# A change to a kernel

A Trainium2 kernel in raw Bass. Each change is traced through the code before it is run; then its result is given, and at the end why.

## The inputs

From the reference program:

~~~python
D_MODEL = 1024
BATCH = 1
SEQ = 512
DEPTH = 1
CHUNK = 64
N_PREV_CHUNKS = 8
BAND_CHUNKS = N_PREV_CHUNKS + 1
N_HEADS = 16
HEAD_DIM = 64
D_ATTN = N_HEADS * HEAD_DIM
D_CONV = D_MODEL
CONV_WIDTH = 3
MAX_REL = 256
D_FF = 4 * D_MODEL
N_BRANCHES = 2
EPS = 1e-6
NEG_INF = -1e30
Q_BLOCK = 128
SB_WIDTH = D_MODEL // 2
SB_HEAD_DIM = 64
SB_HEADS = SB_WIDTH // SB_HEAD_DIM
ML_WIDTH = D_MODEL - SB_WIDTH
ML_HEADS = 4
ML_HEAD_DIM = ML_WIDTH // ML_HEADS
MIX_WIDTH = SB_WIDTH + ML_WIDTH
CONV_WIDTH_2 = 4
IN_SIZES = (SB_WIDTH, SB_WIDTH, SB_WIDTH, 2 * ML_WIDTH, ML_WIDTH, ML_WIDTH, ML_HEADS, ML_HEADS)
IN_WIDTH = 3 * SB_WIDTH + 4 * ML_WIDTH + 2 * ML_HEADS
PEER_HEADS = 8
PEER_NKEYS = 128
PEER_EXPERTS = PEER_NKEYS * PEER_NKEYS
PEER_TOPK = 16
PEER_QDIM = 256
PEER_HALF = PEER_QDIM // 2
PEER_TOKEN_BLOCK = 128
N_MOD = 6
_drawn_inputs = setup_inputs
def setup_inputs(seed=0):
    out = dict(first_inputs(seed))
    for name, value in second_inputs(seed + 1).items():
        if name != "x":
            out[name + "_2"] = value
    return out
def setup_inputs(seed=0):
    import zlib
    import numpy as np
    out = dict(_drawn_inputs(seed))
    spreads = {}
    factors = {'q_norm_g': 7.044,
     'k_norm_g': 8.0,
     'conv_b': 3.798,
     'b_gate': 7.142,
     'g_norm1_2': 7.891,
     'b_igate_2': 64.0,
     'b_fgate_2': 3.47,
     'g_q_sb_2': 8.0,
     'g_k_sb_2': 8.0,
     'g_out_sb_2': 45.507,
     'g_out_ml_2': 29.055,
     'g_norm2_2': 12.988}
    for name, (base, spread) in spreads.items():
        noise = np.random.default_rng([zlib.crc32(name.encode()), seed]).standard_normal(out[name].shape)
        drawn = base * np.exp(spread * noise) if base else spread * noise
        out[name] = __import__('jax').numpy.asarray(drawn.astype(out[name].dtype))
    for name, factor in factors.items():
        out[name] = (out[name] * factor).astype(out[name].dtype)
    return out
~~~

## The kernel

This version passes the check below. Parts that the changes do not touch are left out, as marked.

~~~python
from contextlib import ExitStack
import concourse.bass as bass
from concourse import mybir
F32 = mybir.dt.float32
U32 = mybir.dt.uint32
ACT = mybir.ActivationFunctionType
ALU = mybir.AluOpType
AX = mybir.AxisListType
S, D, P = 512, 1024, 128
T, HALVES, TT = 256, 2, 2
KT = D // P
EPS = 1e-6
# ... lines 13 to 16 left out
NML, HDML = 4, 128
SBW = NH2 * HD2
# ... lines 19 to 23 left out
LAX = {"skip_group_check": True}
COLS = {}
# ... lines 26 to 32 left out
(CG, XC, BG, GC, GA, CP, Q1, K1, V1, AP_, WO, UP, DN, ADA, Q2, K2, V2, VM, QKM, OM, WO2, PQ) = range(22)
COUNT = {CG: 4, XC: 4, BG: 4, GC: 4, GA: 4, CP: 4, Q1: 4, K1: 4, V1: 4, AP_: 4, WO: 4, UP: 16, DN: 16, ADA: 24,
         Q2: 2, K2: 2, V2: 2, VM: 2, QKM: 4, OM: 2, WO2: 4, PQ: 8}
WHERE = {CG: ("w_in", 4096), XC: ("w_in", 5120), BG: ("w_in", 3072), Q1: ("w_in", 0), K1: ("w_in", 1024),
# ... lines 37 to 58 left out
ADA_EARLY, ADA_FIRST = 18, 6
def evacuates(n):
    _, kind, i = SEQ[n]
# ... lines 62 to 106 left out
BUF, TIMES, BEFORE = {}, {}, {}
# ... lines 108 to 119 left out
    _, kind, i = SEQ[n]
    return 8 * FILL1.index(kind) + 2 * i + t
def build(nc, a, out):
    ctx = ExitStack()
    with ctx:
        def sb(name, shape, dt=F32):
            return ctx.enter_context(nc.sbuf_tensor(name, shape, dt))
        def sem(name):
            return ctx.enter_context(nc.semaphore(name))
# ... lines 129 to 132 left out
        ident = sb("ident", [P, P])
        ones_d = sb("ones_d", [P, P])
        half_sel = sb("half_sel", [P, 70])
        ml_sel = sb("ml_sel", [P, 67])
        spread = sb("spread", [P, 8, HD1])
# ... lines 138 to 140 left out
        after = sb("after", [P, P])
# ... lines 142 to 144 left out
        scr = sb("scr", [P, 4, T])
        rstd = sb("rstd", [P, T])
        spare = sb("spare", [P, 4, T])
        toep = sb("toep", [P, 2, 512])
        hroot = sb("hroot", [P, T])
# ... lines 150 to 156 left out
        w_if = sb("w_if", [P, KT, 2 * NML])
# ... lines 158 to 178 left out
        PS = ctx.enter_context(nc.psum_tensor("PS", [P, 8, 512], F32))
        PSF = PS[:, :, :].rearrange("p b n -> p (b n)")
# ... lines 181 to 188 left out
        X = [units(0, 8), units(64, 8)]
        GA_ = [units(64, 8), units(0, 8)]
        H = units(8, 8)
        PROB = rows_of(72, 4, 512)
# ... lines 193 to 199 left out
        QS, KS, VS, VL, KM, QM = units(16, 4), units(20, 4), rows_of(24, TT, SBW), rows_of(28, TT, SBW), units(32, 4), units(36, 4)
        KS0, VS0, VL0, KM0 = units(40, 4), rows_of(44, TT, SBW), rows_of(48, TT, SBW), units(52, 4)
        OMT = units(56, 4)
        QKR = rows_of(72, 8, T + 3)
        SBB = [(60, 64, 67.5, 72, 75.5), (60, 0, 3.5, 72, 75.5)]
        def mixed(m):
            return QS[:, m, :] if m < 4 else H[:, m - 4, :]
        QUERY = units(16, 8)
# ... lines 208 to 215 left out
        UV = [uv0[:, r, :] for r in range(NUV0)] + [ringf[:, r * 2 * D:(r + 1) * 2 * D] for r in range(NRING)]
# ... lines 217 to 219 left out
        PROBT = [scr, spare]
# ... lines 221 to 225 left out
        def sb_bufs(hf):
            n = ncausal(hf)
            neg, z0, z1, a0, a1 = (flat(u, n) for u in SBB[hf])
            return neg, [z0, z1], [a0, a1, scr[:, :, :].rearrange("p a t -> p (a t)")[:, 0:n]]
# ... lines 230 to 233 left out
        def col(name, k=0):
            return par[:, COLS[name] + k:COLS[name] + k + 1]
# ... lines 236 to 241 left out
        sq_done, ms_done, rt_done, rr_done, hb_done, hn_done = (sem(n) for n in (
            "sq_done", "ms_done", "rt_done", "rr_done", "hb_done", "hn_done"))
# ... lines 244 to 257 left out
        ml_qk, ml_bc, ml_arg, ml_exp, ml_em, ml_p, ml_mm, ml_abs, ml_max, ml_rec, ml_y, mixed_gain = (sem(n) for n in (
            "ml_qk", "ml_bc", "ml_arg", "ml_exp", "ml_em", "ml_p", "ml_mm", "ml_abs", "ml_max", "ml_rec", "ml_y",
            "mixed_gain"))
# ... lines 261 to 268 left out
            eng.wait_ge(tile_done, 2 * PE_BLOCK[n] + t + 1)
        def evac_wait(eng, n, t):
            eng.wait_ge(evac[LANE[n][t]], LANE_NO[n][t] + 1)
        def out_tile(n, t):
# ... lines 273 to 278 stand in the diff
            elif on_pe(e):
                eng.wait_ge(moe_mm, PE_NO[e] + 1)
            else:
                eng.wait_ge(acc_done, e + 1 - PE_NO[e])
        block = ctx.enter_context(nc.Block())
        @block.sync
        def _(sp):
            def toeplitz(hf, h):
# ... lines 287 to 291 left out
                src = a["rel_pad"].tensor
                sp.dma_start(toep[0:64, h % 2, 64:w], bass.AP(src, h * 640 + 64, [[1, 64], [1, w - 64]]))\
                    .then_inc(toep_loaded[h % 2], 16)
                sp.dma_start(toep[64:128, h % 2, 0:w], bass.AP(src, h * 640 + 64, [[1, 64], [1, w]]))\
# ... lines 296 to 312 left out
            for n in range(NB):
                hf, kind, i = SEQ[n]
                if (hf, kind, i) == (0, XC, 0):
                    sp.dma_start(w_if[:, :, :], a["w_if"].rearrange("p (k g) -> p k g", g=2 * NML)).then_inc(w_if_loaded, 16)
# ... lines 317 to 333 left out
                if (hf, kind, i) == (0, PQ, 0):
# ... lines 335 to 337 left out
                    sp.wait_ge(hn_done, 24)
                    sp.dma_start(kv_dram, flat(20, 16 * T)).then_inc(kv_stored, 16)
                if (kind, i) == (PQ, 0):
                    sp.wait_ge(mixed_gain, 4 * (hf + 1))
# ... lines 342 to 348 left out
        def _(gp):
            gp.memset(ones_d[:, :], 1.0 / D).then_inc(consts, 1)
            gp.memset(epsc[:, :], EPS).then_inc(consts, 1)
            gp.memset(half_sel[:, :], 0.0).then_inc(consts, 1)
            gp.memset(ml_sel[:, :], 0.0).then_inc(consts, 1)
            gp.memset(spread[:, :, :], 0.0).then_inc(consts, 1)
            gp.memset(ident[:, :], 0.0).then_inc(consts, 1)
# ... lines 356 to 360 left out
            gp.memset(half_sel[0:64, 6:7], 1.0 / HD1).then_inc(consts, 1)
            gp.memset(half_sel[64:128, 7:8], 1.0 / HD1).then_inc(consts, 1)
            gp.wait_ge(consts, 12)
            gp.memset(ml_sel[:, 3:4], 1.0 / HDML).then_inc(consts, 1)
# ... lines 365 to 405 left out
        def _(pe):
            def expert_steps():
                yield
                for g in range(1, NG + 1):
                    for s in range(*GROUPS[g - 1]):
                        if on_pe(s):
# ... lines 412 to 418 left out
                            for j in range(2):
                                mm = pe.matmul(PS[:, 6 + j, :], diag[:, n % 4, :], UV[BUF[s]][:, D + 512 * j:D + 512 * j + 512],
                                               start=begins, stop=ends, **LAX)
                            mm.then_inc(moe_mm, 1)
                    yield
            experts_pe = expert_steps()
            def weights_block(n, moving, token_major=False, first=True, last=True, fresh=None, single=False, steps=True):
                pe.wait_ge(w_loaded[n % NRING], 16 * (n // NRING + 1))
                for t in range(2):
                    if first and LANE_NO[n][t]:
                        pe.wait_ge(evac[LANE[n][t]], LANE_NO[n][t])
                    for k in range(KT):
# ... lines 431 to 434 left out
                        if token_major:
                            mm = pe.matmul(out_tile(n, t), mv[:, t * P:(t + 1) * P], w,
                                           start=first and k == 0, stop=last and k == KT - 1)
                        else:
                            mm = pe.matmul(out_tile(n, t), w[:, t * P:(t + 1) * P], mv,
# ... lines 440 to 442 left out
                    mm.then_inc(tile_done, 1)
# ... lines 444 to 453 left out
            def h(k):
                return H[:, k, :]
            def rms(a_):
                for k in range(KT):
# ... lines 458 to 491 stand in the diff
                for t in range(2):
                    evac_wait(pe, NO[hf, V1, 2], t)
                    evac_wait(pe, NO[hf, V1, 3], t)
                for i in range(4):
                    for t in range(2):
                        evac_wait(pe, NO[hf, BG, i], t)
                pe.wait_ge(hn_done, 32 * hf + 16)
                def scores(*items):
# ... lines 500 to 502 left out
                    for own in range(1 - hf, 2):
                        for i in items:
# ... lines 505 to 507 left out
                            if own:
                                pe.matmul(PS[:, i % 3, T * hf:T * hf + w], q, k_[o:o + HD1, hd // 2, 0:w],
                                          start=hf == 0, stop=True, **LAX).then_inc(s_mm, 1)
                            else:
                                pe.matmul(PS[:, i % 3, 0:T], q, K[0][o:o + HD1, hd // 2, :], start=True, stop=True, **LAX)
                def transposes(i):
# ... lines 514 to 517 left out
                    for kt in range(qt + 1):
                        mm = pe.transpose(PS[:, 3 + i % 2, kt * P:(kt + 1) * P], PROB[:, i % 4, kt * P:(kt + 1) * P],
                                          ident[:, :])
                    mm.then_inc(p_xpose, 1)
                def values(pair):
# ... lines 523 to 526 left out
                    for kt in range(n_kt):
                        vv = V[0][:, kt, :] if hf and kt < 2 else v[:, kt - 2 * hf, :]
                        c0 = P if kt == 2 * hf + 1 else 0
                        for odd in range(2):
                            hd, o = 2 * pair + odd, HD1 * odd
                            mm = pe.matmul(PS[o:o + HD1, 5, c0:T], vv[:, hd * HD1:(hd + 1) * HD1], PROBT[odd][:, kt, c0:T],
                                           start=kt == 0, stop=kt == n_kt - 1, **LAX)
                            if kt == n_kt - 1:
                                mm.then_inc(pv_mm, 1)
# ... lines 536 to 557 left out
            def stick_breaking(hf):
                _, _, ab = sb_bufs(hf)
                base, nkt, R0 = NH2 * hf, 2 * hf + 2, 1024
                def logits(c):
# ... lines 562 to 564 left out
                    for kt in range(nkt):
                        at, qs = causal(hf, kt)
                        k_ = KS0[o:o + HD2, c // 2, kt * P:(kt + 1) * P] if hf and kt < 2 else \
                            KS[o:o + HD2, c // 2, (kt - 2 * hf) * P:(kt - 2 * hf + 1) * P]
                        mm = pe.matmul(PSF[:, at], k_, QS[o:o + HD2, c // 2, qs], start=kt % 2 == 0, stop=True, **LAX)
                    mm.then_inc(z_mm, 1)
                def sums(c):
# ... lines 572 to 575 left out
                    for kt in range(nkt):
                        at, qs = causal(hf, kt)
                        mm = pe.matmul(PSF[:, R0 + at.start:R0 + at.stop], tri[:, :], a_[:, at],
                                       start=kt % 2 == 0, stop=True, **LAX)
                        for k2 in range(kt + 1, nkt):
                            at2, qs2 = causal(hf, k2)
                            mm = pe.matmul(PSF[:, R0 + at.start + qs2.start - qs.start:R0 + at.stop], ones_1[:, 0:P],
                                           a_[:, at2], start=False, stop=True, **LAX)
                    mm.then_inc(r_mm, 1)
                def values(c):
# ... lines 586 to 589 left out
                    for kt in range(nkt):
                        at, qs = causal(hf, kt)
                        vv = VS0[:, kt, :] if hf and kt < 2 else VS[:, kt - 2 * hf, :]
                        mm = pe.matmul(PS[o:o + HD2, 4 + pair % 2, qs],
                                       vv[:, c * HD2:(c + 1) * HD2], ab[c % 3][:, at],
                                       start=kt == 0, stop=kt == nkt - 1, **LAX)
                    mm.then_inc(y_mm, 1)
# ... lines 597 to 609 left out
            def mlstm(hf):
                _, _, ab = sb_bufs(hf)
                base, nkt = NML * hf, 2 * hf + 2
# ... lines 613 to 615 left out
                def scores(e):
# ... lines 617 to 619 left out
                    sel = ident[0:NML, e:e + 1].broadcast_to([NML, P])
                    pe.matmul(PS[:, 2, 0:T], sel, row_c, start=True, stop=True)
                    pe.matmul(PS[:, 3, 0:T], sel, row_f, start=True, stop=True).then_inc(ml_bc, 1)
# ... lines 623 to 626 left out
                    for kt in range(nkt):
                        at, qs = causal(hf, kt)
                        k_ = KM0[:, e, kt * P:(kt + 1) * P] if hf and kt < 2 else \
                            KM[:, e, (kt - 2 * hf) * P:(kt - 2 * hf + 1) * P]
                        mm = pe.matmul(PSF[:, at], k_, QM[:, e, qs], start=kt % 2 == 0, stop=True, **LAX)
                    mm.then_inc(ml_qk, 1)
                def values(e):
# ... lines 634 to 636 left out
                    for kt in range(nkt):
                        at, qs = causal(hf, kt)
                        vv = VL0[:, kt, :] if hf and kt < 2 else VL[:, kt - 2 * hf, :]
                        pe.matmul(PS[:, 4 + e % 2, qs], vv[:, e * HDML:(e + 1) * HDML], ab[e % 2][:, at],
                                  start=kt == 0, stop=kt == nkt - 1, **LAX)
                    for kt in range(nkt):
                        at, qs = causal(hf, kt)
                        mm = pe.matmul(PS[:, 4 + e % 2, T + qs.start:2 * T], ones_1[:, 0:P], ab[e % 2][:, at],
                                       start=kt == 0, stop=kt == nkt - 1, **LAX)
                    mm.then_inc(ml_mm, 1)
                scores(0)
                for e in range(NML):
                    if e + 1 < NML:
                        scores(e + 1)
                    values(e)
                pe.wait_ge(ml_y, NML * (hf + 1))
# ... lines 653 to 673 stand in the diff
                attention(hf)
                plain(hf, AP_, lambda k: Q[:, k, :])
                pe.wait_ge(merged_done, 8 * (hf + 1))
                plain(hf, WO, lambda k: GCM[:, k, :])
                def modulation(i):
                    pe.wait_ge(ada_acc, KT * (i + 1))
                    for t in range(2):
                        pe.matmul(PS[:, 5, 2 * i + t:2 * i + t + 1], ada_sums[:, i, t * P:(t + 1) * P], ones_1[:, 0:1],
# ... lines 682 to 700 left out
                    pe.wait_ge(mod_done, 1)
                    for i in range(ADA_EARLY, COUNT[ADA]):
                        modulation(i)
                plain(hf, QKM, h, fresh=KT * (4 * hf + 2))
                m = 0
# ... lines 706 to 728 stand in the diff
                        evac_wait(pe, NO[hf, V2, i], t)
                if hf:
                    pe.wait_ge(kv_loaded, 16)
                pe.wait_ge(gate_row, 8 * hf + 2)
                stick_breaking(hf)
                pe.wait_ge(z_in, NH2 * (hf + 1))
                pe.wait_ge(gate_row, 8 * hf + 8)
                for kt in range(TT):
                    mm = pe.transpose(PS[:, 0, kt * NML:(kt + 1) * NML], row_b[:, kt * P:(kt + 1) * P], ident[0:NML, 0:NML])
                mm.then_inc(b_xpose, 1)
                for i in range(2):
                    for t in range(2):
# ... lines 741 to 750 stand in the diff
                rms(4 * hf + 3)
                pe.wait_ge(sub_loaded, 16 * (hf + 1))
                def side_scores(m):
                    evac_wait(pe, NO[hf, PQ, m // 2], m % 2)
                    if m >= 2:
                        pe.wait_ge(sc_done, 16 * hf + m - 1)
                    for tt in range(TT):
                        mm = pe.matmul(PS[:, 4 + m % 2, tt * P:(tt + 1) * P], QUERY[:, m % 8, tt * P:(tt + 1) * P],
                                       SUBT[:, m, :], start=True, stop=True, **LAX)
                    mm.then_inc(sc_mm, 1)
# ... lines 761 to 775 left out
                for g in range(8):
                    src, tt, part = H if g < 4 else X[hf], g % 4 // 2, g % 2
                    if g >= 2:
                        pe.wait_ge(tok_copy, 10 * hf + g - 1)
                    for j in range(4):
                        mm = pe.transpose(PS[:, 4 + g % 2, j * P:(j + 1) * P],
                                          src[:, 4 * part + j, tt * P:(tt + 1) * P], ident[:, :])
                    mm.then_inc(tok_xpose, 1)
                if hf == 0:
                    for g in range(2):
                        pe.wait_ge(tok_copy, 7 + g)
                        for j in range(4):
                            k = 40 + 4 * g + j
                            mm = pe.matmul(PS[:, 4 + g, j * P:(j + 1) * P], mod[:, k:k + 1].broadcast_to([P, P]),
                                           ident[:, :], start=True, stop=True, **LAX)
                        mm.then_inc(tok_xpose, 1)
# ... lines 792 to 798 left out
        def _(act):
# ... lines 800 to 839 left out
            def rms_squares(a_, src, ready):
                ready_for(ACT.Sqrt)
                for k in range(KT):
# ... lines 843 to 845 left out
                    act.activation(scr[:, k % 4, :], src[:, k, :], ACT.Square).then_inc(rms_sq, 1)
# ... lines 847 to 865 left out
            def head_root(hf, which):
                at = 32 * hf + 8 * which
# ... lines 868 to 940 left out
            def half(hf):
# ... lines 942 to 957 left out
                for i in range(16):
                    n = NO[hf, UP, i]
                    for t in range(2):
# ... lines 961 to 964 left out
                        act.activation(u, u, ACT.Square).then_inc(relu_sq, 1)
# ... lines 966 to 994 left out
                act.activation(row_a, row_a, ACT.Ln, bias=ones_1[0:NML, 0:1]).then_inc(gate_act, 1)
# ... lines 996 to 998 left out
                act.wait_ge(ms_done, 32 * hf + 24)
# ... lines 1000 to 1011 left out
                for c in range(NH2):
# ... lines 1013 to 1019 left out
                    dst = VL[:, t, BW * i:BW * i + BW] if kind == VM else OMT[:, 2 * i + t, :]
# ... lines 1021 to 1023 left out
                    elif hf:
                        owe(1)
                    settle()
                for j in range(4):
                    evac_wait(act, NO[hf, OM, j // 2], j % 2)
                    act.activation(OMT[:, j, :], OMT[:, j, :], ACT.Tanh, scale=0.5).then_inc(om_tanh, 1)
                nkt, mb = 2 * hf + 2, NML * hf
                act.wait_ge(y_mm, NH2 * (hf + 1))
                def ml_exps(e):
# ... lines 1033 to 1035 left out
                    act.activation(scr[:, e % 2, :], PS[:, 3, 0:T], ACT.Exp, scale=-1.0).then_inc(ml_em, 1)
# ... lines 1037 to 1039 left out
                for e in range(NML):
                    if e + 1 < NML:
                        ml_exps(e + 1)
                    act.wait_ge(ml_mm, mb + e + 1)
                    if e >= 2:
                        act.wait_ge(ml_y, mb + e - 1)
# ... lines 1046 to 1055 stand in the diff
                def score_copy(m):
                    act.wait_ge(sc_mm, 16 * hf + m + 1)
                    act.activation(SCORES.rearrange("p (t m) n -> p t m n", m=16)[:, :, m, :],
                                   PS[:, 4 + m % 2, 0:T].rearrange("p (t n) -> p t n", n=NK),
                                   ACT.Copy).then_inc(sc_done, 1)
# ... lines 1061 to 1079 left out
                for g in range(8 if hf else 10):
# ... lines 1081 to 1085 left out
                    act.activation(dst, PS[:, 4 + g % 2, :], ACT.Copy).then_inc(tok_copy, 1)
# ... lines 1087 to 1100 left out
        def _(dve):
            square = [P, TOPK, TOPK]
            def routing(item):
# ... lines 1104 to 1108 left out
                dve.tensor_tensor(cand.rearrange("p (i j) -> p i j", j=TOPK), side_v[0].unsqueeze(2).broadcast_to(square),
                                  side_v[1].unsqueeze(1).broadcast_to(square), ALU.add).then_inc(cand_done, 1)
# ... lines 1111 to 1127 left out
                dve.tensor_tensor(oh, pos[:, :, :].rearrange("p s k -> p (s k)").unsqueeze(2).broadcast_to([P, 32, 16]),
                                  iota16[:, :].unsqueeze(1).broadcast_to([P, 32, 16]), ALU.is_equal).then_inc(picked, 1)
                dve.wait_ge(picked, 5 * item + 3)
                keys = lists_i[:, 32 * it:32 * it + 32].rearrange("p (s i) -> p s i", s=2)
                dve.tensor_tensor(oh4, oh4, keys.unsqueeze(2).broadcast_to([P, 2, TOPK, 16]), ALU.mult).then_inc(picked, 1)
# ... lines 1133 to 1135 left out
                dve.scalar_tensor_tensor(experts[:, 16 * it:16 * it + 16], picks[:, 0, :], float(NK), picks[:, 1, :],
                                         ALU.mult, ALU.add).then_inc(routed, 1)
# ... lines 1138 to 1164 left out
            def accumulate(g):
                dve.wait_ge(coef_done, g + 1)
                for s in range(*GROUPS[g]):
                    if not on_pe(s):
# ... lines 1169 to 1172 left out
                        if n == (s // NSLOT) * NSLOT - PE_NO[s // NSLOT * NSLOT]:
                            dve.tensor_scalar(acc[:, :], v, c, None, ALU.mult).then_inc(acc_done, 1)
                        else:
                            dve.wait_ge(acc_done, n)
                            dve.scalar_tensor_tensor(acc[:, :], v, c, acc[:, :], ALU.mult, ALU.add).then_inc(acc_done, 1)
            def finish(t):
# ... lines 1179 to 1187 left out
                dve.tensor_tensor(acc[:, :], acc[:, :], gate2[:, :], ALU.mult).then_inc(fin_a, 1 if shared else 2)
# ... lines 1189 to 1224 left out
            def rms_scale(a_, src, gain):
                dve.wait_ge(rms_rec, a_ + 1)
                for k in range(KT):
                    dve.scalar_tensor_tensor(H[:, k, :], src[:, k, :], gain(k), rstd[:, :], ALU.mult, ALU.mult)\
                        .then_inc(h_done, 1)
            def rms_modulate(a_, g, src):
                n0 = KT * (2 * (a_ // 4) + g)
                dve.wait_ge(rms_rec, a_ + 1)
                for k in range(KT):
                    dve.scalar_tensor_tensor(H[:, k, :], src[:, k, :], gs[:, g, k:k + 1], rstd[:, :],
                                             ALU.mult, ALU.mult).then_inc(h_pre, 1)
                    dve.wait_ge(h_pre, n0 + k + 1)
                    dve.tensor_scalar(H[:, k, :], H[:, k, :], mod[:, 24 * g + k:24 * g + k + 1], None, ALU.add)\
                        .then_inc(h_done, 1)
# ... lines 1239 to 1247 stand in the diff
                base = 2 * NH1 * hf
                def biased(i):
                    hd, qt = divmod(i, TT)
                    w = (2 * hf + qt + 1) * P
# ... lines 1252 to 1255 left out
                    dve.scalar_tensor_tensor(PROB[:, i % 4, 0:w], PS[:, i % 3, 0:w], HD1 ** -0.5,
                                             toep[:, hd % 2, w - 1::-1], ALU.mult, ALU.add).then_inc(s_biased, 1)
# ... lines 1258 to 1267 left out
                def y_copy(pair):
                    dve.wait_ge(pv_mm, NH1 * hf + 2 * pair + 2)
                    dve.tensor_copy(Q[:, pair, :], PS[:, 5, 0:T]).then_inc(y_done, 1)
                def fill_tile(j):
                    kind, i, t = FILL1[j // 8], j % 8 // 2, j % 2
                    n = NO[hf, kind, i]
                    if kind == CP:
                        tile_wait(dve, n, t)
                        evac_wait(dve, NO[hf, GC, i], t)
                        dve.scalar_tensor_tensor(GCM[:, j % 8, :], GCM[:, j % 8, :], 1.0, out_tile(n, t),
                                                 ALU.add, ALU.mult).then_inc(evac_sem(n, t), 1)
                biased(0)
                biased(1)
                for i in range(N_ITEMS + 1):
# ... lines 1282 to 1289 left out
                    for j in filled(i):
                        if j % 2:
                            tick(hf, FILL1[j // 8], j % 8 // 2)
                        elif hf and j in MORE:
                            next(experts_dve)
                y_copy(7)
            def half(hf):
# ... lines 1297 to 1300 left out
                def modulation(kind):
                    for _, i in zip(range(N_ADA[kind]), ada):
                        n, ac = NO[0, ADA, i], ada_sums[:, i, :]
                        dve.wait_ge(w_loaded[n % NRING], 16 * (n // NRING + 1))
                        dve.tensor_scalar(ac, ring[:, n % NRING, 0, :], silu_c[:, 0:1], None, ALU.mult).then_inc(ada_acc, 1)
                        for k in range(1, KT):
                            dve.wait_ge(ada_acc, KT * i + k)
                            dve.scalar_tensor_tensor(ac, ring[:, n % NRING, k, :], silu_c[:, k:k + 1], ac, ALU.mult, ALU.add)\
                                .then_inc(ada_acc, 1)
                def mod_part(g):
                    c0, c1 = ((0, 2 * ADA_EARLY), (2 * ADA_EARLY, 48))[g]
                    dve.wait_ge(ada_mm, c1)
                    dve.tensor_tensor(mod[:, c0:c1], PS[:, 5, c0:c1], par[:, COLS["b_ada"] + c0:COLS["b_ada"] + c1], ALU.add)\
                        .then_inc(mod_done, 1)
                    dve.wait_ge(mod_done, g + 1)
                    gain = COLS[("norm1_2", "norm2_2")[g]]
                    dve.scalar_tensor_tensor(gs[:, g, :], mod[:, 24 * g + 8:24 * g + 16], 1.0, par[:, gain:gain + 8],
                                             ALU.add, ALU.mult).then_inc(gain_done, 1)
# ... lines 1319 to 1323 left out
                only_ticks(hf, Q1)
                for which, kind, tiles, gain in ((0, K1, Q, "q_g"), (1, V1, K[hf], "k_g")):
                    for i in range(4):
                        if i == 1:
# ... lines 1328 to 1335 stand in the diff
                    dve.memset(UC[:, :, 0:2], 0.0).then_inc(carried, 1)
                else:
                    dve.wait_ge(x_stored, 16)
                    dve.tensor_copy(UC[:, :, 0:2], ucarry[:, :, :]).then_inc(carried, 1)
# ... lines 1340 to 1342 left out
                for i in range(4):
                    n = NO[hf, XC, i]
                    for t in range(2):
# ... lines 1346 to 1348 left out
                        dve.tensor_tensor(u, out_tile(n, t), u, ALU.mult).then_inc(evac_sem(n, t), 1)
# ... lines 1350 to 1357 left out
                for i in range(4):
                    n = NO[hf, BG, i]
                    for t in range(2):
                        j = 2 * i + t
                        c, at = tmp[:, j % 2, :], 8 * hf + j
# ... lines 1363 to 1365 left out
                        dve.tensor_scalar(c, UC[:, j, 2:T + 2], col("conv_w", 16 + j), col("conv_b", j), ALU.mult, ALU.add)\
                            .then_inc(conv_a, 1)
                        dve.wait_ge(conv_a, 2 * at + 1)
                        dve.scalar_tensor_tensor(c, UC[:, j, 1:T + 1], col("conv_w", 8 + j), c, ALU.mult, ALU.add)\
                            .then_inc(conv_a, 1)
                        dve.wait_ge(conv_a, 2 * at + 2)
                        dve.scalar_tensor_tensor(c, UC[:, j, 0:T], col("conv_w", j), c, ALU.mult, ALU.add).then_inc(conv_b, 1)
                        dve.wait_ge(conv_b, at + 1)
                        tile_wait(dve, n, t)
                        dve.tensor_tensor(YC[hf][:, j, :], out_tile(n, t), c, ALU.mult).then_inc(evac_sem(n, t), 1)
# ... lines 1376 to 1389 left out
                for i in range(4):
                    n = NO[hf, WO, i]
                    for t in range(2):
                        tile_wait(dve, n, t)
                        dve.scalar_tensor_tensor(x[:, 2 * i + t, :], out_tile(n, t), 0.5, x[:, 2 * i + t, :],
                                                 ALU.mult, ALU.add).then_inc(evac_sem(n, t), 1)
# ... lines 1396 to 1421 left out
                def conv(j):
                    i, t = divmod(j, 2)
                    c, at = tmp[:, j % 2, :], 4 * (8 * hf + j)
# ... lines 1425 to 1427 left out
                    dve.tensor_scalar(c, QKR[:, j, 3:T + 3], col("conv_w_2", 24 + j), None, ALU.mult).then_inc(conv2, 1)
                    for back in (1, 2, 3):
                        dve.wait_ge(conv2, at + back)
                        dve.scalar_tensor_tensor(c, QKR[:, j, 3 - back:T + 3 - back], col("conv_w_2", 8 * (3 - back) + j), c,
                                                 ALU.mult, ALU.add).then_inc(conv2, 1)
                def silu(j):
                    dve.wait_ge(tanh_qk, 8 * hf + j + 1)
                    dst = (QM if j < 4 else KM)[:, j % 4, :]
                    dve.scalar_tensor_tensor(dst, dst, 1.0, tmp[:, j % 2, :], ALU.add, ALU.mult).then_inc(silu_qk, 1)
# ... lines 1437 to 1449 left out
                dve.memset(neg, 0.0).then_inc(neg_done, 1)
                dve.wait_ge(neg_done, 5 * hf + 1)
                for j in range(2):
                    c0 = T * (2 * hf + j)
# ... lines 1454 to 1465 stand in the diff
                    if part == 0:
                        dve.wait_ge(gate_act, 3 * hf + 3)
                        dve.wait_ge(gate_row, at + 2)
                        dve.scalar_tensor_tensor(row_f, row_f, 0.0, row_a, ALU.min, ALU.subtract).then_inc(gate_row, 1)
                        dve.wait_ge(gate_row, at + 3)
                        dve.tensor_tensor_scan(row_a, ones_1[0:NML, :], row_f, carry[:, 0:1] if hf else 0.0,
                                               ALU.mult, ALU.add).then_inc(gate_row, 1)
                    if part == 1:
                        dve.wait_ge(gate_row, at + 4)
                        dve.tensor_tensor(row_b, row_b, row_a, ALU.subtract).then_inc(gate_row, 1)
                        dve.wait_ge(gate_row, at + 5)
                        dve.tensor_tensor_scan(row_c, row_b, row_b, carry[:, 1:2] if hf else 0.0, ALU.max, ALU.max)\
                            .then_inc(gate_row, 1)
                    if part == 2:
                        dve.wait_ge(gate_row, at + 6)
# ... lines 1481 to 1484 left out
                    if part == 3:
                        dve.wait_ge(carried, 6)
                        dve.wait_ge(gate_row, at + 7)
                        dve.tensor_scalar(row_c, row_c, -1.0, None, ALU.mult).then_inc(gate_row, 1)
                dve.wait_ge(neg_done, 5 * hf + 3)
                def logits_in(c):
# ... lines 1491 to 1493 left out
                    dve.scalar_tensor_tensor(zb[c % 2], PSF[:, 0:ncol], HD2 ** -0.5, neg, ALU.mult, ALU.add).then_inc(z_in, 1)
# ... lines 1495 to 1497 left out
                def y_copy(pair):
                    dve.wait_ge(y_mm, base + 2 * pair + 2)
                    dve.tensor_copy(mixed(pair), PS[:, 4 + pair % 2, 0:T]).then_inc(y2_copy, 1)
# ... lines 1501 to 1503 left out
                for c in range(NH2):
# ... lines 1505 to 1516 left out
                    elif hf:
# ... lines 1518 to 1520 left out
                dve.tensor_copy(b_cols[:, 2 * hf:2 * hf + 2, :], PS[:, 0, 0:TT * NML].rearrange("p (t h) -> p t h", h=NML))\
                    .then_inc(b_copy, 1)
                mb = NML * hf
                for j in range(2):
                    c0 = T * (2 * hf + j)
                    dve.tensor_copy(neg[:, c0:c0 + P], after[:, :]).then_inc(neg_done, 1)
                dve.wait_ge(neg_done, 5 * hf + 5)
                dve.wait_ge(b_copy, hf + 1)
                def ml_weights(e):
# ... lines 1530 to 1532 left out
                    for kt in range(nkt):
                        at, qs = causal(hf, kt)
                        dve.scalar_tensor_tensor(zb[e % 2][:, at], PS[:, 2, qs], b_cols[:, kt, e:e + 1], neg[:, at],
                                                 ALU.add, ALU.add).then_inc(ml_arg, 1)
                def ml_product(e):
# ... lines 1538 to 1541 left out
                    dve.scalar_tensor_tensor(ab[e % 2], PSF[:, 0:ncol], 0.25 * HDML ** -0.5, zb[e % 2], ALU.mult, ALU.mult)\
# ... lines 1543 to 1545 left out
                for i in range(4):
                    dve.wait_ge(om_tanh, 4 * hf + i + 1)
                    dve.tensor_scalar(OMT[:, i, :], OMT[:, i, :], 0.5, 0.5, ALU.mult, ALU.add).then_inc(om_done, 1)
                for e in range(NML):
                    if e + 1 < NML:
                        ml_weights(e + 1)
                        ml_product(e + 1)
                    den = scr[:, 2 + e % 2, :]
                    dve.wait_ge(ml_abs, mb + e + 1)
                    dve.tensor_tensor(den, den, scr[:, e % 2, :], ALU.max).then_inc(ml_max, 1)
                    dve.wait_ge(ml_max, mb + e + 1)
                    dve.reciprocal(den, den).then_inc(ml_rec, 1)
# ... lines 1558 to 1568 stand in the diff
                        j = 2 * i + t
                        tile_wait(dve, n, t)
                        dve.scalar_tensor_tensor(x[:, j, :], out_tile(n, t), mod[:, 16 + j:17 + j], x[:, j, :],
                                                 ALU.mult, ALU.add).then_inc(evac_sem(n, t), 1)
                    tick(hf, WO2, i)
                rms_inverse(4 * hf + 3)
                rms_modulate(4 * hf + 3, 1, x)
                for m in range(16):
                    for tt in range(TT):
                        j, at = 16 * tt + m, 5 * (32 * hf + TT * m + tt)
# ... lines 1579 to 1582 left out
                        dve.wait_ge(top_done, at + 1)
                        dve.max_index(i8[:, 0:8], v8[:, 0:8], sc).then_inc(top_done, 1)
                        dve.wait_ge(top_done, at + 2)
                        dve.match_replace(sc, v8[:, 0:8], sc, NEG).then_inc(top_done, 1)
                        dve.wait_ge(top_done, at + 3)
                        dve.max(v8[:, 8:16], sc).then_inc(top_done, 1)
                        dve.wait_ge(top_done, at + 4)
# ... lines 1590 to 1598 left out
                if hf == 0:
                    rms_inverse(4)
                    dve.wait_ge(tok_xpose, 4)
                    rms_scale(4, X[1], lambda k: col("norm1", k))
                    dve.wait_ge(tok_copy, 10)
            dve.wait_ge(par_loaded, 16)
            dve.tensor_scalar(half_b[:, :], par[:, COLS["b_gate"]:COLS["b_gate"] + 16], 0.5, None, ALU.mult).then_inc(halved, 1)
            dve.wait_ge(consts, 20)
            rms_inverse(0)
            rms_scale(0, X[0], lambda k: col("norm1", k))
# ... lines 1609 to 1617 left out
def kernel(**inputs):
# ... lines 1619 to 1625 left out
    def lay_block(kind, i):
        name, c0 = WHERE[kind]
# ... lines 1628 to 1663 left out
~~~

## The check

Each version is built for the chip and then run in the instruction-level simulator with its race detector on. The run must end, and the outputs must be finite and agree with the reference within bounds. A version can fail by a data race, a semaphore race, a deadlock, NaN or inf, wrong values, a read of memory that it has not written, or a refusal by the build. The simulator fills memory that was never written with NaN and refuses most reads of bytes that still belong to an earlier tile.

## Change 1, to the kernel above

~~~diff
--- before.py
+++ after.py
@@ -273,6 +273,12 @@
             return PS[:, LANE_BANK[LANE[n][t]], 0:T]
         def evac_sem(n, t):
             return evac[LANE[n][t]]
+        def spread_at(which, j, odd):
+            if which == 3:
+                return 4 * odd + j, 0
+            return 4 + 2 * odd, T * (j % 2)
+        def mixed_square(j, odd):
+            return (spare if odd else scr)[:, j, :]
         def consumed(eng, e):
             if e < 0:
                 eng.wait_ge(stored, 16 * -e)
@@ -458,34 +464,32 @@
                     pe.wait_ge(rms_sq, KT * a_ + k + 1)
                     pe.matmul(PS[:, 4, 0:T], ones_d[:, :], scr[:, k % 4, :], start=k == 0, stop=k == KT - 1)\
                         .then_inc(rms_mm, 1)
-            def head_mean(hf, which, i):
-                m = 32 * hf + 8 * which + i
-                pe.wait_ge(sq_done, m + 1)
-                if which == 3 and i >= 4:
-                    sel = ml_sel[:, 3 - i % 4:67 - i % 4]
-                else:
-                    sel = half_sel[:, 6 - 2 * (i % 4):70 - 2 * (i % 4)]
-                o = 64 * (i // 4)
-                if i == 0 and which:
+            def head_means(hf, which, j):
+                at = 32 * hf + 8 * which + 2 * j
+                if j == 0 and which:
                     pe.wait_ge(rt_done, 4 * hf + which)
-                pe.matmul(PS[o:o + 64, 5, 0:T], sel, scr[:, m % 4, :], start=i % 4 == 0, stop=i % 4 == 3, **LAX)\
-                    .then_inc(ms_done, 1)
-            def head_spread(hf, which, i):
-                m = 32 * hf + 8 * which + i
-                if i == 0:
+                pe.wait_ge(sq_done, at + 2)
+                for odd in range(2):
+                    if which == 3 and odd:
+                        sel = ml_sel[:, 3 - j:67 - j]
+                    else:
+                        sel = half_sel[:, 6 - 2 * j:70 - 2 * j]
+                    src = mixed_square(j, odd) if which == 3 else scr[:, 2 * (j % 2) + odd, :]
+                    pe.matmul(PS[64 * odd:64 * odd + 64, 5, 0:T], sel, src, start=j == 0, stop=j == 3, **LAX)\
+                        .then_inc(ms_done, 1)
+            def head_spreads(hf, which, j):
+                if j == 0:
                     pe.wait_ge(rr_done, 4 * hf + which + 1)
-                b, c0 = (i % 4, 0) if which == 3 else (4, T * (i % 2))
-                if which == 3 and i >= 4:
-                    pe.wait_ge(hn_done, m - 3)
-                if which < 3 and i >= 2 and i % 2 == 0:
-                    pe.wait_ge(hn_done, m)
-                o = 64 * (i // 4)
-                if which == 3 and i >= 4:
-                    sel = ident[o:o + 64, o + i % 4:o + i % 4 + 1].broadcast_to([64, P])
-                else:
-                    sel = spread[o:o + 64, 2 * (i % 4):2 * (i % 4) + 2, :].rearrange("p a b -> p (a b)")
-                pe.matmul(PS[:, b, c0:c0 + T], sel, hroot[o:o + 64, :], start=True, stop=True, **LAX)\
-                    .then_inc(hb_done, 1)
+                if which < 3 and j >= 2:
+                    pe.wait_ge(hn_done, 32 * hf + 8 * which + 2 * j - 2)
+                for odd in range(2):
+                    o, (b, c0) = 64 * odd, spread_at(which, j, odd)
+                    if which == 3 and odd:
+                        sel = ident[o:o + 64, o + j:o + j + 1].broadcast_to([64, P])
+                    else:
+                        sel = spread[o:o + 64, 2 * j:2 * j + 2, :].rearrange("p a b -> p (a b)")
+                    pe.matmul(PS[:, b, c0:c0 + T], sel, hroot[o:o + 64, :], start=True, stop=True, **LAX)\
+                        .then_inc(hb_done, 1)
             def attention(hf):
                 k_, v = K[hf], V[hf]
                 base = 2 * NH1 * hf
@@ -653,21 +657,20 @@
             def half(hf):
                 for i in range(4):
                     for t in weights_block(NO[hf, Q1, i], h, fresh=4 * hf * KT if i == 0 else None):
-                        if hf and 2 * i + t == 1:
+                        if hf and 2 * i + t == 2:
                             pe.wait_ge(tok_copy, 10)
-                        if 2 * i + t:
-                            head_mean(hf, 0, 2 * i + t - 1)
+                        if i and t == 0:
+                            head_means(hf, 0, i - 1)
                 for which, kind in ((0, K1), (1, V1)):
                     for i in range(4):
                         for t in weights_block(NO[hf, kind, i], h, token_major=kind == V1):
                             j = 2 * i + t
                             if j == 0:
-                                head_mean(hf, which, 7)
-                            elif kind == K1:
-                                head_mean(hf, 1, j - 1)
+                                head_means(hf, which, 3)
+                            elif kind == K1 and t == 0:
+                                head_means(hf, 1, i - 1)
                             if 3 <= j < 7:
-                                head_spread(hf, which, 2 * j - 6)
-                                head_spread(hf, which, 2 * j - 5)
+                                head_spreads(hf, which, j - 3)
                 plain(hf, CG, h)
                 plain(hf, XC, h)
                 plain(hf, BG, h)
@@ -706,23 +709,20 @@
                 for kind in (Q2, K2, V2):
                     for i in range(2):
                         for _ in weights_block(NO[hf, kind, i], h, token_major=kind == V2):
-                            if 1 <= m <= 8:
-                                head_mean(hf, 2, m - 1)
+                            if m in (2, 4, 6, 8):
+                                head_means(hf, 2, m // 2 - 1)
                             if m >= 10:
-                                head_spread(hf, 2, 2 * m - 20)
-                                head_spread(hf, 2, 2 * m - 19)
+                                head_spreads(hf, 2, m - 10)
                             m += 1
                 pe.wait_ge(w_if_loaded, 16)
-                head_spread(hf, 2, 4)
-                head_spread(hf, 2, 5)
+                head_spreads(hf, 2, 2)
                 for k in range(KT):
                     for g in range(2):
-                        mm = pe.matmul(PS[32 * g:32 * g + NML, 6 + g, 0:T], w_if[:, k, g * NML:(g + 1) * NML], H[:, k, :],
+                        mm = pe.matmul(PS[32 * g:32 * g + NML, 7, 0:T], w_if[:, k, g * NML:(g + 1) * NML], H[:, k, :],
                                        start=k == 0, stop=k == KT - 1, **LAX)
                         if k == KT - 1:
                             mm.then_inc(gate_mm, 1)
-                head_spread(hf, 2, 6)
-                head_spread(hf, 2, 7)
+                head_spreads(hf, 2, 3)
                 pe.wait_ge(hn_done, 32 * hf + 24)
                 for i in range(2):
                     for t in range(2):
@@ -741,10 +741,10 @@
                         evac_wait(pe, NO[hf, VM, i], t)
                         evac_wait(pe, NO[hf, OM, i], t)
                 mlstm(hf)
-                for i in range(8):
-                    head_mean(hf, 3, i)
-                for i in range(8):
-                    head_spread(hf, 3, i)
+                for j in range(4):
+                    head_means(hf, 3, j)
+                for j in range(4):
+                    head_spreads(hf, 3, j)
                 pe.wait_ge(hn_done, 32 * hf + 32)
                 pe.wait_ge(mixed_gain, 4 * (hf + 1))
                 plain(hf, WO2, mixed)
@@ -1046,10 +1046,9 @@
                     act.activation(scr[:, 2 + e % 2, :], PS[:, 4 + e % 2, T:2 * T], ACT.Abs).then_inc(ml_abs, 1)
                 ready_for(ACT.Sqrt)
                 act.wait_ge(ml_y, NML * (hf + 1))
-                for m in range(8):
-                    if m >= 4:
-                        act.wait_ge(ms_done, 32 * hf + 24 + m - 3)
-                    act.activation(scr[:, m % 4, :], mixed(m), ACT.Square).then_inc(sq_done, 1)
+                for j in range(4):
+                    for odd in range(2):
+                        act.activation(mixed_square(j, odd), mixed(j + 4 * odd), ACT.Square).then_inc(sq_done, 1)
                 head_root(hf, 3)
                 only_ticks(hf, WO2)
                 rms_squares(4 * hf + 3, X[hf], lambda k: evac_wait(act, NO[hf, WO2, k // 2], k % 2))
@@ -1239,9 +1238,9 @@
             def head_inverse(hf, which):
                 dve.wait_ge(rt_done, 4 * hf + which + 1)
                 dve.reciprocal(hroot[:, :], hroot[:, :]).then_inc(rr_done, 1)
-            def head_scale(hf, which, i, tile, gain):
-                b, c0 = (i % 4, 0) if which == 3 else (4, T * (i % 2))
-                dve.wait_ge(hb_done, 32 * hf + 8 * which + (i if which == 3 else i | 1) + 1)
+            def head_scale(hf, which, j, odd, tile, gain):
+                b, c0 = spread_at(which, j, odd)
+                dve.wait_ge(hb_done, 32 * hf + 8 * which + 2 * j + 1 + (odd if which == 3 else 1))
                 dve.scalar_tensor_tensor(tile, tile, gain, PS[:, b, c0:c0 + T],
                                          ALU.mult, ALU.mult).then_inc(hn_done, 1)
             def attention(hf):
@@ -1328,8 +1327,8 @@
                             head_inverse(hf, which)
                         for j in (2 * i, 2 * i + 1):
                             if 3 <= j < 7:
-                                head_scale(hf, which, 2 * j - 6, tiles[:, 2 * j - 6, :], col(gain))
-                                head_scale(hf, which, 2 * j - 5, tiles[:, 2 * j - 5, :], col(gain))
+                                head_scale(hf, which, j - 3, 0, tiles[:, 2 * j - 6, :], col(gain))
+                                head_scale(hf, which, j - 3, 1, tiles[:, 2 * j - 5, :], col(gain))
                         tick(hf, kind, i)
                         modulation(kind)
                 if hf == 0:
@@ -1454,12 +1453,12 @@
                     dve.tensor_copy(neg[:, c0:c0 + P], strict[:, :]).then_inc(neg_done, 1)
                 tick(hf, V2, 0)
                 for m in range(8):
-                    head_scale(hf, 2, m, (QS if m < 4 else KS)[:, m % 4, :], col("q_g_2" if m < 4 else "k_g_2"))
+                    head_scale(hf, 2, m // 2, m % 2, (QS if m < 4 else KS)[:, m % 4, :], col("q_g_2" if m < 4 else "k_g_2"))
                     if m == 3:
                         tick(hf, V2, 1)
                 for g, row in enumerate((row_b, row_f)):
                     dve.wait_ge(gate_mm, 2 * hf + g + 1)
-                    dve.tensor_scalar(row, PS[32 * g:32 * g + NML, 6 + g, 0:T],
+                    dve.tensor_scalar(row, PS[32 * g:32 * g + NML, 7, 0:T],
                                       par[32 * g:32 * g + NML, COLS["b_i"] + g:COLS["b_i"] + g + 1], None, ALU.add).then_inc(gate_row, 1)
                 at = 8 * hf
                 def gate_rows(part):
@@ -1558,11 +1557,11 @@
                     dve.wait_ge(ml_rec, mb + e + 1)
                     dve.tensor_tensor(mixed(4 + e), PS[:, 4 + e % 2, 0:T], den, ALU.mult).then_inc(ml_y, 1)
                 head_inverse(hf, 3)
-                for m in range(8):
-                    head_scale(hf, 3, m, mixed(m), col("g_out_sb", m))
-                    if m >= 4:
-                        dve.wait_ge(hn_done, 32 * hf + 25 + m)
-                        dve.tensor_tensor(mixed(m), mixed(m), OMT[:, m - 4, :], ALU.mult).then_inc(mixed_gain, 1)
+                for j in range(4):
+                    head_scale(hf, 3, j, 0, mixed(j), col("g_out_sb", j))
+                    head_scale(hf, 3, j, 1, mixed(j + 4), col("g_out_ml", j))
+                    dve.wait_ge(hn_done, 32 * hf + 26 + 2 * j)
+                    dve.tensor_tensor(mixed(j + 4), mixed(j + 4), OMT[:, j, :], ALU.mult).then_inc(mixed_gain, 1)
                 for i in range(4):
                     n = NO[hf, WO2, i]
                     for t in range(2):
~~~

### Trace

1. Hunks in order.
 - Helpers: `spread_at(which, j, odd)` gives (bank, column); `mixed_square(j, odd)` gives `scr[:, j, :]` or `spare[:, j, :]`.
 - PE: `head_means` and `head_spreads` issue two matmuls each (partition halves 0 and 64) in place of one; bank 5 for means, banks 4 and 6 (which < 3) or 0 to 7 (which == 3) for spreads; semaphores sq_done, rt_done, ms_done, rr_done, hn_done, hb_done.
 - PE `half`: call sites of Q1, K1, V1 move to pairs.
 - PE second branch: Q2/K2/V2 call sites move; the gate matmuls go from banks 6 and 7 to bank 7 alone, partitions 0 and 32.
 - PE after `mlstm`: four pairs of means, then four pairs of spreads.
 - ACT: squares for which 3 go to `scr` and `spare`, and the wait on ms_done goes.
 - DVE: `head_scale` takes j, odd; call sites in K1/V1, V2 and the mixed norm; the gate read moves to bank 7.

2. Which row does each tile's mean land in? Before, tile i used partitions 64*(i//4) and column selector i%4. Now odd picks the half and j the selector. Tile 2j+odd for which < 3 sits at half odd, rows 2j and 2j+1: `half_sel[:, 6-2j:70-2j]` puts column 6 of the selector at output row 2j. The spread reads `hroot[o:o+64]` with `spread[o:o+64, 2*j:2*j+2, :]`, the same half and rows. For which 3, odd 0 is mixed(j) and odd 1 is mixed(j+4) with `ml_sel[:, 3-j:67-j]`, row j of the upper half; `ident[64:128, 64+j]` picks that row. Four j per half, as four i per half before. `spread` is set up for both halves in left-out lines, but the old code read it at both o = 0 and o = 64, with the same columns 0 to 7. The maps agree.

3. Do the accumulation groups survive? Means use bank 5, partitions 0-63 and 64-127, interleaved: odd 0 start, odd 1 start, and so on. The Trainium skill's PSUM page makes the zero region the bank times the quadrants written. M = 64 gives quadrants 0-1 and 2-3, disjoint. Each group starts at j = 0 and ends at j = 3, and all 64 columns of the selector write rows, so accumulation is right.

4. Square sources for which < 3. The ACT side for which 0, 1, 2 is in left-out lines and writes `scr[:, m % 4, :]` by the old reader. New src is `scr[:, 2*(j%2)+odd]`, which for m = 2j+odd is m % 4: j=0 gives 0,1; j=1 gives 2,3; j=2 gives 0,1. It matches. The wait `sq_done >= 32hf+8*which+2j+2` covers both. ACT presumably writes slot m%4 again after ms_done at m-3; the increments on ms_done are still one per matmul in order. Square m=4 needs mean 0 done: head_means(0) needs squares 0,1 only. No cycle.

5. Is the square itself produced in time for the call position? In Q1, head_means(i-1) comes after the t = 0 tile of block i (m = 2i yielded). It needs squares 2i-2 and 2i-1, whose tiles were already issued. For i = 1: squares 0, 1 from block 0, issued. i = 3: head_means(2). Then K1 j = 0 calls head_means(0, 3): squares 6 and 7, all Q1 tiles issued. So four pairs. K1: t == 0 with j != 0, i = 1..3 gives head_means(1, 0..2); V1's j = 0 gives head_means(1, 3). Counts are 8 each.

6. `rt_done` wait: head_means(hf, 1, 0) waits rt_done >= 4hf+1, the root of Q having read bank 5. That root waits ms_done 8 (left out, `head_root`), reached at K1 j=0. The call is at K1 j = 2. Fine. For half 1, which = 0 has no rt wait, as before; bank 5 at hf=1 is shared with token transposes, `PS[:, 4 + g % 2]`. The wait `tok_copy >= 10` moved from 2i+t==1 to ==2, and the first head_means is at 2i+t == 2 (i=1, t=0). In the loop body the wait precedes head_means. Good: bank 5 is read by ACT for odd g, and by 10 all are done.

7. Bank 4 and bank 6 for which < 3. `spread_at` returns `4 + 2*odd, T*(j % 2)`. Before, only bank 4 was used, column T*(i%2). Now odd = 1 writes bank 6. Who else holds bank 6 at those times? PE's expert accumulators use `PS[:, 6 + j, :]`, j = 0, 1, that is, banks 6 and 7, with `start=begins`. `experts_pe` is stepped inside `weights_block(..., steps=True)` and, by `MORE`, in attention at hf = 1. So is an expert group open in bank 6 during half 1's K1/V1 or Q2/K2/V2/gate? The gate matmuls of the passing code used banks 6 and 7 with start=True at k = 0 in both halves, over partitions 0-3 and 32-35 of full bank width 0:T.

8. On the old gate code at hf = 1: bank 6 quadrant 0, bank 7 quadrant 1 were overwritten with plain data in columns 0:T. If experts of half 0 were open in banks 6-7 at that point, the passing code would have corrupted them. So at the gate point in half 1 no expert accumulator is open in those banks. At K1/V1 of half 1 the old code used only bank 4. Are experts of half 0 running then? `only_ticks(hf, Q1)`, `tick(hf, kind, i)`, and `elif hf and j in MORE: next(experts_dve)` show that expert accumulation runs during half 1's first branch. `GROUPS`, `NG` and `tick` are left out, but `tick(hf, V2, 0)` in the second branch also appears, and the ACT stick-breaking code carries `elif hf: owe(1)`.

9. When is a PE group open? `pe.matmul(PS[:, 6 + j, :], diag..., start=begins, stop=ends)`: a group spans the PE experts of one token slot block, NSLOT experts, with `acc` finished in `finish(t)`. Two token tiles t in each half. The half-0 experts are consumed from half 1 on, and the half-1 experts after the loop. The group therefore stays open across several blocks, and the steps happen inside `weights_block` where `steps` holds. Q1 through V1 of half 1 are ordinary `weights_block` calls with steps default True. So the spreads of V1 and K1 at hf = 1 write bank 6 columns 0:512 on all 128 partitions with start=True.

10. Is there a lane in bank 6 instead? `out_tile` returns `PS[:, LANE_BANK[LANE[n][t]], 0:T]`; the lane banks are left out. rms uses bank 4, means 5, scores 0-2, transposes 3-4, values 5. Attention runs with fill tiles (`fill_tile`) while banks 0-5 are busy with scores, transposes and values, so those fill tiles' lanes must be in banks 6 and 7 in at least one half, unless experts hold them. With GC/GA/CP filling during attention in both halves, lanes in 6 and 7 clash with open expert groups at hf = 1 in the same way. So expert groups open across half 1's attention would have corrupted fills; attention at half 1 also steps experts under `elif hf and j in MORE`. The two uses coexist in a passing version, hence one of them is not simultaneously in banks 6 and 7.

11. `begins` and `ends` are computed in left-out lines. Inside a step g the loop `for s in range(*GROUPS[g - 1])` issues the matmuls and only then yields. If begins were per slot block (NSLOT = many), the group would cross yields. The gate at hf = 1 wrote the same banks between V2 and `stick_breaking`, while `elif hf` in stick-breaking still advances experts on DVE and ACT. That gate use of both banks passed; so no expert group was open in them there. The printed lines do not decide whether a group is open in K1's V1 span.

12. Change of the gate: both rows now go to bank 7, partitions 0-3 and 32-35, quadrants 0 and 1. The skill says groups in different quadrants of one bank are independent. M = 4 rounds to 32 partitions, so no overlap. Interleaved starts are safe. DVE reads row g after `gate_mm >= 2hf+g+1`: g = 0's read of bank 7 quadrant 0 may start when gate_mm is 1, while PE's last matmul (k = 7, g = 1) writes bank 7 quadrant 1. Different quadrants of one bank do not collide by the skill's measurement, though a simulator that guards by whole bank would object. Does anything force the wait to be later? DVE reaches the gate read after eight head_scales, m = 7 needing `hb_done >= 32hf+16+8`, which is incremented by head_spreads(hf, 2, 3), issued after the gate matmuls. Matmuls complete in program order, so hb_done at that value means both gate groups finished. Closed.

13. Why did the gate leave bank 6? Because spreads odd = 1 now live there: head_spreads(2, 2) precedes, DVE reads bank 6 while the gate runs. That deliberate move shows bank 6 is live at that moment.

14. WAR on the spread slots, which < 3. j = 0 writes col 0 of banks 4 and 6, j = 1 writes col T, and j = 2 waits hn_done >= base+2j-2 = base+2: pair 0 scaled. j = 3 waits base+4: pair 1 scaled. But j = 1 writes banks 4 and 6 while DVE may be reading pair 0 in the same banks. At j = 1 there is no hn_done wait. PE write bank 4 cols 256:512 against DVE read bank 4 cols 0:256, all quadrants. Before: i = 0, 1 both wrote bank 4, cols 0 and T; `head_scale` waited `(i | 1) + 1`, so both were written before either was read; i = 2 waited hn_done >= m, i.e. both read. So the old code serialised bank 4 pair by pair, and never had a PE write beside a DVE read.

15. New run, which = 0, hf = 0. hb_done 2 after pair 0. head_scale(0,0,0,0) waits 0+0+1+1 = 2, then reads bank 4 cols 0:256 on all partitions. PE goes on to the next V1 (K1) weight tile, then head_spreads(0, 0, 1): j = 1 is < 2, so no wait; the only other waits come from weights_block: `w_loaded`, and `evac` of the lane. In K1, spreads run at tiles j = 3, 4, 5, 6: pairs 0, 1, 2, 3. Between pair 0 and pair 1 PE runs tile 4's eight matmuls, and its lane wait concerns an earlier tile's evacuation, by some engine left out here. DVE's scale of pair 0 runs after head_inverse and its ticks at its own pace.

16. Can DVE be reading bank 4 at the moment pair 1 is written? DVE order in K1: for i = 1, head_inverse, then j in (2, 3): head_scale pair 0 both; then `tick` and `modulation(kind)`; then i = 2: pair 1, pair 2. Nothing by semaphore makes PE's pair-1 write wait for DVE's pair-0 read. `evac_wait` on lanes: K1 tile lanes may be evacuated by ACT; no printed line ties them to hn_done. The accesses sit in one bank and the same quadrants: the skill's PSUM page says TensorE write against VectorE read there raises PSUM_COLLISION even at disjoint columns.

17. Later pairs have the same shape. j = 2 waits hn_done >= base+2, so pair 0 is done, yet pair 1 (cols T of the same banks) may be under read while pair 2 writes cols 0. j = 3 waits base+4, so pair 1 is done, but pair 2 (cols 0) may be under read. At which = 2 the order is plainer: `head_spreads(hf, 2, 0)` at m = 10 and 1 at m = 11, then 2 and 3, while DVE runs its eight scales back to back; j = 2 passes as soon as pair 0 is done, exactly when DVE starts reading pair 1 in banks 4 and 6. That overlap is the normal schedule.

18. Which 3 for comparison: `4*odd + j`, one bank per tile, eight banks, written once. Banks 4 and 5: bank 4 is odd 1, j = 0, and mlstm values read bank 4 and 5 until ml_y, which PE waited on. Bank 5 is odd 1, j = 1, holding the means; rr_done follows rt_done, so the root has read it. Banks 0-3 were read by mlstm work that ended before ml_y. Banks 6 and 7 are new, with experts or lanes the left-out question. Spare is PROBT[1] (`PROBT = [scr, spare]`); scr squares come after ml_y, and scr den slots are read before it. DVE waits: mixed product waits hn_done 32hf+26+2j, i.e. 24+2j+2, right; `mixed_gain` counts four.

19. Weighing. The value maps, counts and deadlock checks close. The unclosed place is PSUM banks 4 and 6: pair j+1 is written by PE while DVE reads pair j, since the hn_done wait looks two pairs back where the old one looked one pair back. No printed semaphore orders them, and the columns differ but the bank and quadrants agree. Bank 6 against lanes or experts is a second, undecided risk of the same class. The forecast is a bank conflict, reported as a race, met first in K1 or at the latest in the second branch's spreads.

Verdict before the run: it fails with a data race (chance of passing: 22 in 100).

### Result

The version failed with a data race.

~~~text
PsumBankConflict: PSUM bank conflict (core 0): PE WRITE(PS) and the earlier DVE READ(PS) both use PSUM bank 4, partitions 0-31, and nothing orders them: the earlier instruction is DVE instruction #54 and engine PE is only synchronized with DVE instructions through #53.
Prior Instruction I-12078 : DVE TensorScalarPtr wait:S[hb_done]>=2 out=[dt.float32@reg_set+4096:[[20736, 128], [1, 256]]] in=[dt.float32@reg_set+4096:[[20736, 128], [1, 256]], dt.float32@par_set+176:[[182, 128], [1, 1]], dt.float32@PS_set+2048:[[4096, 128], [1, 256]]] op0=AluOpType.mult reverse0=False op1=AluOpType.mult reverse1=False apply_transpose=False is_tensor_scalar_addr=False is_scalar_tensor_tensor=True is_tensor_tensor_scan=False negate_second_output=False  update:S[hn_done]++1
Current Instruction I-2912 :  PE Matmult out=[dt.float32@PS_set+2304:[[4096, 128], [1, 256]]] in=[dt.float32@hroot_set:[[256, 64], [1, 256]], dt.float32@spread_set+128:[[512, 64], [1, 128]]] start_tensor_calc=True stop_tensor_calc=True tile_size=(64, 128) tile_position=(0, 0)  update:S[hb_done]++1
~~~

## Trying a fix

Steps 15 and 16 found it: DVE #54 reads PS+2048 after `hb_done` reaches 2; PE writes PS+2304 from `spread_set+128`, so j = 1, odd 0. PE knows DVE only through #53. Every pair from the second must wait for `hn_done` at base + 2*j, as before the change.

~~~diff
--- before.py
+++ after.py
@@ -481,6 +481,6 @@
                 if j == 0:
                     pe.wait_ge(rr_done, 4 * hf + which + 1)
-                if which < 3 and j >= 2:
-                    pe.wait_ge(hn_done, 32 * hf + 8 * which + 2 * j - 2)
+                if which < 3 and j:
+                    pe.wait_ge(hn_done, 32 * hf + 8 * which + 2 * j)
                 for odd in range(2):
                     o, (b, c0) = 64 * odd, spread_at(which, j, odd)
~~~

Pairs 1 to 3 now wait for 2, 4 and 6 scales past the base, so both reads of the pair before are over in banks 4 and 6. The old even tiles waited for these same counts at the same tiles, and each awaited scale needs only spreads already issued, so no cycle is likely. The first pair follows `rr_done`. The remaining risk is bank 6: a left-out lane or an open expert group in half 1 could meet the spreads there. Chance of passing: 77 in 100.

The patched version passed the check.

The run confirms that the wait on the pair before clears the reported conflict in the simulator, and that the bank 6 risk in the forecast does not show there; the patched version was not run on a chip. The patch cures the fault and keeps the paired means and spreads. It gives up writing one pair while DVE scales the previous one. The column switch `T * (j % 2)` in `spread_at` stays but buys no overlap.

## Why change 1 failed

The deciding rule is bank by quadrant, not address. It stands in the check's message and in the Trainium skill's PSUM page, which measures `PSUM_COLLISION` for a TensorE write against a VectorE read at disjoint columns, so a chip is harmed whenever the two overlap in time. Before the change, `(i | 1) + 1` and `hn_done >= m` kept each pair's writes and reads apart.

The trace in hindsight. Step 15 decided it, naming the very pair reported, and step 14 gave the reason.

No step that carries the verdict was contradicted by the runs, but at least three details are wrong. Step 15 says that the only other waits between pairs 0 and 1 come from `weights_block`; at K1's tile 4 PE first runs `head_means(hf, 1, 1)`, which waits for `sq_done` (12 at `hf` 0). That wait is on squares, and the message shows that it does not order pair 0's scale. Step 7 calls `0:T` the full bank width; it is 256 of 512 columns. Step 17's eight scales are not quite back to back, since `tick(hf, V2, 1)` stands after the fourth.

Steps 7 to 11 rested on left-out lines (`LANE_BANK`, `begins`, `MORE`) and stayed undecided. Step 9 still states that an expert group stays open across several blocks; no printed line shows that, and step 11 leaves it open. The patched version still writes bank 6 for `which < 3` and banks 0 to 7 for `which` 3; its pass settles the doubt over lanes and experts for the simulator only. The gap that step 17 finds at pairs 2 and 3 follows from the printed waits, but no run reported it before the patch closed it; its claim that overlap "is the normal schedule" is likely, not shown.

To carry over. When a change re-pairs tiles over PSUM banks, recount each reuse wait by bank and quadrant, not by column: a second column range in a bank and quadrant that VectorE or ScalarE may still be reading gives no double buffer for TensorE.
